# A change to a kernel

A Trainium2 kernel in Tile for eight cores. Each change is traced through the code before it is run; then its result is given, and at the end why.

## The inputs

From the reference program:

~~~python
D_MODEL = 2048
BATCH = 1
SEQ = 256
DEPTH = 1
D_FF = 5504
SSD_D_INNER = 2048
SSD_HEAD_DIM = 64
SSD_HEADS = SSD_D_INNER // SSD_HEAD_DIM
SSD_GROUPS = 4
SSD_HEADS_PER_GROUP = SSD_HEADS // SSD_GROUPS
SSD_STATE = 128
SSD_CONV = 4
SSD_CHUNK = 128
SSD_CONV_DIM = SSD_D_INNER + 2 * SSD_GROUPS * SSD_STATE
S5_WIDTH = 1024
S5_GROUP_SIZE = 16
S5_GROUPS = S5_WIDTH // S5_GROUP_SIZE
S5_STATE = 64
OFF_XBC = SSD_D_INNER
OFF_DT = OFF_XBC + SSD_CONV_DIM
OFF_U = OFF_DT + SSD_HEADS
OFF_GATES = OFF_U + S5_WIDTH
IN_COLS = OFF_GATES + 2 * D_MODEL
N_ADA = 9
EPS = 1e-6
kernel_name = "hybrid_ssd_s5_gated_macaron_block"
~~~

The reference program's inputs, by name, type and shape, before any split over the cores:

~~~text
x: bfloat16 [1, 256, 2048]
c: bfloat16 [1, 2048]
w_ada: bfloat16 [1, 2048, 18432]
b_ada: bfloat16 [1, 18432]
norm_ffn1: bfloat16 [1, 2048]
w_ffn1_in: bfloat16 [1, 2048, 11008]
w_ffn1_out: bfloat16 [1, 5504, 2048]
norm_mix: bfloat16 [1, 2048]
w_in: bfloat16 [1, 2048, 10272]
conv_w: bfloat16 [1, 4, 3072]
conv_b: bfloat16 [1, 3072]
dt_bias: bfloat16 [1, 32]
a_log: bfloat16 [1, 32]
d_ssd: bfloat16 [1, 32]
ssd_norm_w: bfloat16 [1, 2048]
w_a_proj: bfloat16 [1, 2048, 2048]
s5_lambda_re: bfloat16 [1, 64, 64]
s5_lambda_im: bfloat16 [1, 64, 64]
s5_b_re: bfloat16 [1, 64, 64, 16]
s5_b_im: bfloat16 [1, 64, 64, 16]
s5_c_re: bfloat16 [1, 64, 16, 64]
s5_c_im: bfloat16 [1, 64, 16, 64]
s5_d: bfloat16 [1, 64, 16]
s5_log_dt: bfloat16 [1, 64]
w_b_glu: bfloat16 [1, 1024, 4096]
w_out: bfloat16 [1, 2048, 2048]
norm_ffn2: bfloat16 [1, 2048]
w_ffn2_in: bfloat16 [1, 2048, 11008]
w_ffn2_out: bfloat16 [1, 5504, 2048]
norm_final: bfloat16 [2048]
~~~

## The kernel

This version passes the check below. Parts that the changes do not touch are left out, as marked.

~~~python
import math
from concourse import mybir
import concourse.bass as bass
import concourse.tile as tile
BF = mybir.dt.bfloat16
F32 = mybir.dt.float32
HF = mybir.dt.float16
I32 = mybir.dt.int32
AF = mybir.ActivationFunctionType
ALU = mybir.AluOpType
AX = ("core_a", "core_b", "hbm")
D = 2048
FF = 5504
FL = 688
FP = 704
EPS = 1e-6
OFF_XBC = 2048
OFF_DT = 5120
OFF_U = 5152
OFF_G = 6176
MAGIC = 12582912.0
TWO_PI = 6.2831850
HID_S = 1.0 / 64
SND_S = 1.0 / 16
XG_S = 1.0 / 16
DEPTH = 3
# ... lines 27 to 49 left out
def kernel(tc, ins, outs):
    nc = tc.nc
    out = outs[0]
    V, S, G, T = nc.vector, nc.scalar, nc.gpsimd, nc.tensor
    pid = nc.partition_id()
    pid_g = pid // 2
    def spdma(o, i):
        return nc.sync.dma_start(out=o, in_=i)
    big = []
    def wdma(o, i, after=None):
        d = nc.sync.dma_start(out=o, in_=i)
        if len(big) >= DEPTH:
            tc.add_manual_dep(d.ins, big[-DEPTH].ins.name,
                              mybir.DependencyInfo(mybir.DependencyClass.Sync, mybir.DependencyReason.DATA),
                              reason="bounded queue")
        big.append(d)
        return d
# ... lines 67 to 73 left out
    ):
        def tmp(shape, dt, name, tag="tmp", bufs=5):
            return act.tile(shape, dt, name=name, tag=tag, bufs=bufs)
        def small(shape, dt, name):
            return cst.tile(shape, dt, name=name)
        def acc(name, shape=(128, 512), dt=F32):
            return psp.tile(list(shape), dt, name=name, tag="acc", bufs=5)
        def msc(name, shape=(128, 512), dt=F32):
            return psp.tile(list(shape), dt, name=name, tag="msc", bufs=3)
        RS = rcv.tile([128, 8, 2, 256], HF, name="RS")
        R1 = rcv.tile([128, 8, 2, 258], HF, name="R1")
        R2 = rcv.tile([128, 8, 2, 258], HF, name="R2")
        mods1 = rcv.tile([128, 8, 4], F32, name="mods1")
        ssg = [rcv.tile([128, 8, 2], F32, name=f"ssg{i}") for i in range(4)]
# ... lines 88 to 93 left out
        with coll as cc:
            sem_i = [0]
            def bcast(o, i, acq=None, **pat):
                s = cc.sems[sem_i[0]]
                sem_i[0] += 1
                inc = cc.remote_dma_broadcast_einops(o, i, remote_sem=s, **pat)
                cc.wait_inc(s, 16, acquire=[o if acq is None else acq])
            ident = small([128, 128], BF, "ident")
            ones_bf = small([128, 128], BF, "ones_bf")
# ... lines 103 to 116 left out
            spdma(prA[0:16, :], ins["c"][0].rearrange("(k p) -> k p", p=128))
            spdma(prA[34:36, :], ins["norm_ffn1"][0].rearrange("(k p) -> k p", p=128))
            wdma(xt[0][:], ins["x"][0, 0:128, :])
            bv = ins["b_ada"][0].rearrange("(m d) -> m d", d=2048)
            for h in range(2):
                spdma(prA[16 + 9 * h:25 + 9 * h, :], bv[:, bass.ds(pid * 256 + 128 * h, 128)])
            wadav = ins["w_ada"][0].rearrange("(k p) c -> p k c", p=128)
            def load_ada(m):
                ts_ = []
                for q in range(2):
                    t = wts.tile([128, 8, 256], BF, name=f"ada{m}_{q}", tag="ada", bufs=4)
                    for e in range(2):
                        wdma(t[:, 4 * e:4 * e + 4, :],
                             wadav[:, 8 * q + 4 * e:8 * q + 4 * e + 4, bass.ds(pid * 256 + 2048 * m, 256)])
                    ts_.append(t)
                return ts_
            def load_ffn_in(w, nm, hook=None):
                wv = w[0].rearrange("(k p) c -> p k c", p=128)
                ts_ = []
                for q in range(4):
                    t = wts.tile([128, 4, 1440], BF, name=f"{nm}_{q}", tag="big", bufs=6)
                    G.memset(t[:, :, FL:FP], 0.0)
                    for e in range(2):
                        for ab in range(2):
                            wdma(t[:, 2 * e:2 * e + 2, 752 * ab:752 * ab + FL],
                                 wv[:, 4 * q + 2 * e:4 * q + 2 * e + 2, bass.ds(pid * FL + FF * ab, FL)])
                            if hook:
                                hook()
                    V.tensor_copy(t[:, :, 704:752], t[:, :, 1392:1440])
                    ts_.append(t)
                return ts_
            def load_ffn_out(w, nm):
                t = wts.tile([128, 6, 2048], BF, name=nm, tag="outw", bufs=1)
                wv = w[0, 0:640, :].rearrange("(k p) c -> p k c", p=128)
                for q in range(5):
                    for e in range(2):
                        wdma(t[:, q, 1024 * e:1024 * e + 1024], wv[:, q, 1024 * e:1024 * e + 1024])
                wdma(t[0:48, 5, :], w[0, 640:688, :])
                return t
            wada = {}
            wada[1] = load_ada(1)
            wada[0] = load_ada(0)
            wdma(xt[1][:], ins["x"][0, 128:256, :])
            xsl = tmp([128, 2, 256], BF, "xsl")
            spdma(xsl[:], ins["x"][0].rearrange("(t p) d -> p t d", p=128)[:, :, bass.ds(pid * 256, 256)])
            prB = small([49, 128], BF, "prB")
            rowsB = {}
            cur = [0]
            pend = []
            def prow(key, n, src):
                rowsB[key] = cur[0]
                pend.append((prB[cur[0]:cur[0] + n, :], src))
                cur[0] += n
# ... lines 170 to 202 left out
            pend_i = iter(pend)
            def hook():
                for _ in range(2):
                    nxt = next(pend_i, None)
                    if nxt is not None:
                        spdma(*nxt)
# ... lines 209 to 216 left out
            modc = small([128, 9, 2], F32, "modc")
            def ada_mod(m):
                ps = msc(f"psm{m}", (128, 2))
                for h in range(2):
                    for k in range(16):
                        T.matmul(ps[:, h:h + 1], lhsT=wada[m][k // 8][:, k % 8, 128 * h:128 * h + 128],
                                 rhs=c_act[:, k:k + 1], start=(k == 0), stop=(k == 15))
                for h in range(2):
                    V.tensor_tensor(out=modc[:, m, h:h + 1], in0=ps[:, h:h + 1],
                                    in1=colA[:, 16 + 9 * h + m:17 + 9 * h + m], op=ALU.add)
            def gain(name, norm_col, m):
                g = small([128, 2], F32, name)
                V.scalar_tensor_tensor(out=g[:], in0=modc[:, m, :], scalar=1.0, in1=norm_col,
                                       op0=ALU.add, op1=ALU.mult)
                return g
# ... lines 232 to 254 left out
            xres = act.tile([128, 2, 256], F32, name="xres", tag="xf", bufs=2)
# ... lines 256 to 267 left out
            h1 = act.tile([128, 16, 256], HF, name="h1", tag="h", bufs=1)
# ... lines 269 to 275 left out
            V.tensor_copy(colB[:, 0:nB], psB[:, 0:nB])
            def cB(key, n=1):
                return colB[:, rowsB[key]:rowsB[key] + n]
            s5r = tmp([4, 3, 128], F32, "s5r")
# ... lines 280 to 298 left out
            def s4(name):
                return small([128, 4], F32, name)
            def tt(o, a, b, op):
                V.tensor_tensor(out=o, in0=a, in1=b, op=op)
            def ts(o, a, s1, s2, o0, o1):
                V.tensor_scalar(out=o, in0=a, scalar1=s1, scalar2=s2, op0=o0, op1=o1)
            def wrap(o, a, scratch):
                ts(scratch, a, MAGIC, -MAGIC, ALU.add, ALU.add)
                tt(o, a, scratch, ALU.subtract)
# ... lines 308 to 402 left out
                            channel_multiplier=-1, compare_op=ALU.is_ge, fill=0.0)
            def ffn1_in(h, w_in, fillers):
                hid = act.tile([128, 6, 256], HF, name="hid1", tag="hid", bufs=1)
                pss = [(acc if j < 5 else msc)(f"pf1_{j}", (128, 2, 256)) for j in range(6)]
                def group(j, q):
                    for ab in range(2 if j < 5 else 1):
                        c0 = 752 * ab + 128 * j
                        for k in range(4 * q, 4 * q + 4):
                            T.matmul(pss[j][:, ab, :], lhsT=w_in[q][:, k % 4, c0:c0 + 128], rhs=h[:, k, :],
                                     start=(k == 0 and ab == 0), stop=(k == 15), skip_group_check=True)
                for q in range(3):
                    for j in range(6):
                        group(j, q)
                for j in range(6):
                    group(j, 3)
                    sa = tmp([128, 256], F32, f"sa1_{j}", tag="sa", bufs=3)
                    if j < 5:
                        S.activation(out=sa[:], in_=pss[j][:, 0, :], func=AF.Silu)
                        V.scalar_tensor_tensor(out=hid[:, j, :], in0=pss[j][:, 1, :], scalar=HID_S, in1=sa[:],
                                               op0=ALU.mult, op1=ALU.mult)
                    else:
                        S.activation(out=sa[64:112, :], in_=pss[j][0:48, 0, :], func=AF.Silu)
                        V.scalar_tensor_tensor(out=hid[0:48, j, :], in0=pss[j][64:112, 0, :], scalar=HID_S,
                                               in1=sa[64:112, :], op0=ALU.mult, op1=ALU.mult)
                    if j in fillers:
                        fillers[j]()
                return hid
            KORD = [2 * r + hf for hf in range(2) for r in range(8)]
            def ffn2_in(R, w_in, rs_fn):
                hid = act.tile([128, 6, 256], HF, name="hid2", tag="hid", bufs=1)
                rst = None
                for j in range(6):
                    pair = []
                    for ab in range(2 if j < 5 else 1):
                        ps = acc(f"pf2_{j}{ab}", (128, 257))
                        c0 = 752 * ab + 128 * j
                        for n, k in enumerate(KORD):
                            T.matmul(ps[:], lhsT=w_in[k // 4][:, k % 4, c0:c0 + 128], rhs=R[:, k // 2, k % 2, 0:257],
                                     start=(n == 0), stop=(n == 15))
                        pair.append(ps)
                    if rst is None:
                        rst = rs_fn()
                    sa = tmp([128, 256], F32, f"sa2_{j}", tag="sa", bufs=3)
                    ta = tmp([128, 256], F32, f"ta2_{j}", tag="ta", bufs=2)
                    bi = tmp([128, 2], F32, f"bi2_{j}", tag="bi", bufs=3)
                    if j < 5:
                        pa, pb = pair[0][:, 0:256], pair[1][:, 0:256]
                        V.tensor_copy(bi[:, 0:1], pair[0][:, 256:257])
                        V.tensor_scalar(out=bi[:, 1:2], in0=pair[1][:, 256:257], scalar1=HID_S, scalar2=None, op0=ALU.mult)
                        V.tensor_tensor(out=ta[:], in0=pa, in1=rst[:], op=ALU.mult)
                        S.activation(out=sa[:], in_=ta[:], func=AF.Silu, bias=bi[:, 0:1])
                        tb = tmp([128, 256], F32, f"tb2_{j}", tag="ta", bufs=2)
                        V.scalar_tensor_tensor(out=tb[:], in0=pb, scalar=HID_S, in1=rst[:], op0=ALU.mult, op1=ALU.mult)
                        V.scalar_tensor_tensor(out=hid[:, j, :], in0=tb[:], scalar=bi[:, 1:2], in1=sa[:],
                                               op0=ALU.add, op1=ALU.mult)
                    else:
                        ps = pair[0]
                        V.tensor_copy(bi[:, 0:1], ps[:, 256:257])
                        V.tensor_tensor(out=ta[:], in0=ps[:, 0:256], in1=rst[:], op=ALU.mult)
                        V.tensor_scalar(out=ta[64:112, :], in0=ta[64:112, :], scalar1=bi[64:112, 0:1], scalar2=HID_S,
                                        op0=ALU.add, op1=ALU.mult)
                        S.activation(out=sa[64:112, :], in_=ta[0:48, :], func=AF.Silu, bias=bi[0:48, 0:1])
                        V.tensor_tensor(out=hid[0:48, j, :], in0=ta[64:112, :], in1=sa[64:112, :], op=ALU.mult)
                return hid
            def ffn_out(tag, hid, w_out, fill=None):
                for half in range(2):
                    snd = tmp([128, 8, 256], HF, f"snd{tag}{half}")
                    for s2 in range(4):
                        ps = acc(f"po{tag}{half}{s2}", (128, 2, 256))
                        for e in range(2):
                            s = 2 * s2 + e
                            c0 = 256 * s + 128 * half
                            for j in range(6):
                                kk = 128 if j < 5 else 48
                                T.matmul(ps[:, e, :], lhsT=w_out[0:kk, j, c0:c0 + 128], rhs=hid[0:kk, j, :],
                                         start=(j == 0), stop=(j == 5))
                        if s2 % 2 == 0:
                            S.activation(out=snd[:, 2 * s2:2 * s2 + 2, :], in_=ps[:], func=AF.Copy, scale=SND_S / HID_S)
                        else:
                            V.tensor_scalar(out=snd[:, 2 * s2:2 * s2 + 2, :], in0=ps[:], scalar1=SND_S / HID_S,
                                            scalar2=None, op0=ALU.mult)
                    bcast(RS[:, :, half, :], snd[:], rearrange="R p S f -> S p R f")
                    if fill:
                        fill(half)
                sums = []
                for half in range(2):
                    ps = msc(f"pr{tag}{half}", (128, 256))
                    for r in range(8):
                        T.matmul(ps[:], lhsT=ident_h[:], rhs=RS[:, r, half, :], start=(r == 0), stop=(r == 7))
                    sums.append(ps)
                return sums
            hg = small([128, 2], F32, "hg1")
            def fill_a():
                ada_mod(2)
                V.tensor_scalar(out=hg[:], in0=modc[:, 2, :], scalar1=0.5 / SND_S, scalar2=None, op0=ALU.mult)
            wo1 = load_ffn_out(ins["w_ffn1_out"], "wo1")
            for m in (2, 4, 3):
                wada[m] = load_ada(m)
            wi = [wts.tile([128, 4, 1440], BF, name=f"wi_{q}", tag="big", bufs=6) for q in range(4)]
            wiv = ins["w_in"][0].rearrange("(k p) c -> p k c", p=128)
            CU, CB, CC, CX, CDT, CZ, CGA, CGB = 0, 128, 256, 384, 640, 672, 928, 1184
            segs = [
# ... lines 505 to 509 left out
                (CZ, pid * 256, 256),
                (CGA, pid * 256 + OFF_G, 256),
                (CGB, pid * 256 + (OFF_G + 2048), 256),
            ]
            for dst, src, n in segs:
                for q in range(4):
                    wdma(wi[q][:, :, dst:dst + n], wiv[:, 4 * q:4 * q + 4, bass.ds(src, n)])
            hid1 = ffn1_in(h1, wf1, {})
            def fill1(half):
                if half == 0:
                    fill_a()
                    ada_mod(4)
                else:
                    ada_mod(3)
            sums = ffn_out("1", hid1, wo1, fill1)
            wf2 = load_ffn_in(ins["w_ffn2_in"], "wf2")
            mixw = wts.tile([128, 12288], BF, name="mixw", tag="outw", bufs=1)
            wb = mixw[:, 0:4096].rearrange("p (k a c) -> p k a c", k=8, a=2)
            wbv = ins["w_b_glu"][0].rearrange("(k p) c -> p k c", p=128)
            for ab in range(2):
                wdma(wb[:, :, ab, :], wbv[:, :, bass.ds(pid * 256 + 2048 * ab, 256)])
            wa = mixw[:, 4096:8192].rearrange("p (k c) -> p k c", k=16)
            wdma(wa, ins["w_a_proj"][0].rearrange("(k p) c -> p k c", p=128))
            wo = mixw[:, 8192:12288].rearrange("p (k c) -> p k c", k=16)
            wdma(wo, ins["w_out"][0].rearrange("(k p) c -> p k c", p=128))
            def resid(tag, sums, gcol, xprev, gnext):
                xnew = act.tile([128, 2, 256], F32, name=f"x{tag}", tag="xf", bufs=2)
                xg = act.tile([128, 2, 258], HF, name=f"xg{tag}", tag="xg", bufs=3)
                sq = act.tile([128, 2, 256], BF, name=f"sq{tag}", tag="xg", bufs=3)
                for half in range(2):
                    V.scalar_tensor_tensor(out=xnew[:, half, :], in0=sums[half][:], scalar=gcol[:, half:half + 1],
                                           in1=xprev[:, half, :], op0=ALU.mult, op1=ALU.add)
                    S.activation(out=xg[:, half, 0:256], in_=xnew[:, half, :], func=AF.Copy, scale=gnext[:, half:half + 1])
                    V.tensor_tensor(out=sq[:, half, :], in0=xnew[:, half, :], in1=xnew[:, half, :], op=ALU.mult)
                return xnew, xg, sq
            def ss_cols(tag, sq):
                ps = msc(f"pss{tag}", (128, 2))
                for t in range(2):
                    for half in range(2):
                        T.matmul(ps[:, t:t + 1], lhsT=sq[:, half, 128 * t:128 * t + 128], rhs=ones_bf[:, 0:1],
                                 start=(half == 0), stop=(half == 1))
                col = small([128, 2], F32, f"ssc{tag}")
                V.tensor_copy(col[:], ps[:])
                return col
            def exchange(tag, xg, sq, sg, R, m):
                V.tensor_copy(xg[:, :, 256:257], modc[:, m, :].unsqueeze(2))
                V.memset(xg[:, :, 257:258], 0.0)
                for half in range(2):
                    bcast(R[:, :, half, :], xg[:, half, :], repeat="R p f -> S p R f")
                col = ss_cols(tag, sq)
                bcast(sg[:], col[:], repeat="R p f -> S p R f")
                def rs_fn():
                    rc = small([128, 2], F32, f"rc{tag}")
                    V.tensor_reduce(out=rc[:], in_=sg[:].rearrange("p r t -> p t r"), op=ALU.add,
                                    axis=mybir.AxisListType.X)
                    V.tensor_scalar(out=rc[:], in0=rc[:], scalar1=1.0 / D, scalar2=EPS, op0=ALU.mult, op1=ALU.add)
                    G.tensor_tensor(out=rc[:], in0=rc[:], in1=mhalf[:, 0:2], op=ALU.pow)
                    dg = tmp([128, 2, 128], F32, f"dg{tag}", tag="dg", bufs=1)
                    ps = msc(f"psn{tag}", (128, 256))
                    for t in range(2):
                        V.tensor_scalar(out=dg[:, t, :], in0=ident_f[:], scalar1=rc[:, t:t + 1], scalar2=1.0 / XG_S,
                                        op0=ALU.mult, op1=ALU.mult)
                        T.matmul(ps[:, 128 * t:128 * t + 128], lhsT=ones_f[:], rhs=dg[:, t, :], start=True, stop=True)
                    rst = act.tile([128, 256], F32, name=f"rst{tag}", tag="f1k", bufs=2)
                    V.tensor_copy(rst[:], ps[:])
                    return rst
                return rs_fn
            G2 = gain("G2", cB("nmix", 2), 4)
            V.tensor_scalar(out=G2[:], in0=G2[:], scalar1=XG_S, scalar2=None, op0=ALU.mult)
            x1, xg2, sq2 = resid("1", sums, hg, xres, G2)
            rs2 = exchange("2", xg2, sq2, ssg[0], R1, 3)
            rst2 = [None]
            def inproj(name, c0, m=128):
                ps = acc(name, (128, 257))
                for n, k in enumerate(KORD):
                    T.matmul(ps[0:m, :], lhsT=wi[k // 4][:, k % 4, c0:c0 + m], rhs=R1[:, k // 2, k % 2, 0:257],
                             start=(n == 0), stop=(n == 15))
                if rst2[0] is None:
                    rst2[0] = rs2()
                t = tmp([128, 256], F32, "t" + name, tag="ta", bufs=2)
                bi = tmp([128, 2], F32, "bi" + name, tag="bi", bufs=3)
                V.tensor_copy(bi[0:m, 0:1], ps[0:m, 256:257])
                V.tensor_tensor(out=t[0:m, :], in0=ps[0:m, 0:256], in1=rst2[0][0:m, :], op=ALU.mult)
                return t, bi
            tu, bi = inproj("psu", CU)
            mixb = act.tile([128, 4096], BF, name="mixb", tag="h", bufs=1)
# ... lines 596 to 598 left out
            for q in range(2):
                for jj in range(2):
                    ps = msc(f"psbu{q}{jj}", (128, 2, 256))
                    for e in range(2):
                        T.matmul(ps[:, e, :], lhsT=bT[:, q, 2 * jj + e, :], rhs=uT[:], start=True, stop=True)
                    S.copy(out=bu[:, q, 2 * jj:2 * jj + 2, :], in_=ps[:])
            xpad = tmp([128, 4, 259], BF, "xpad")
            V.memset(xpad[:, :, 0:3], 0.0)
            xc = mixb[:, 0:1024].rearrange("p (i f) -> p i f", i=4)
            def conv(i, dg, bias):
                ps = msc(f"pcv{i}", (128, 256))
                for t in range(4):
                    T.matmul(ps[:], lhsT=diag[:, 4 * dg + t, :], rhs=xpad[:, i, t:t + 256], start=(t == 0), stop=(t == 3))
                S.activation(out=xc[:, i, :], in_=ps[:], func=AF.Silu, bias=bias)
            for i, (c0, dg, key) in enumerate(((CB, 2, "cbB"), (CC, 3, "cbC"), (CX, 0, "cb0"), (CX + 128, 1, "cb1"))):
                t, bi = inproj(f"psx_{i}", c0)
                S.activation(out=xpad[:, i, 3:259], in_=t[:], func=AF.Identity, bias=bi[:, 0:1])
                conv(i, dg, cB(key))
            td, bid = inproj("psd", CDT, 4)
            V.tensor_tensor(out=bid[0:4, 1:2], in0=bid[0:4, 0:1], in1=dtbf[:], op=ALU.add)
            BT, CT = xc[:, 0, :], xc[:, 1, :]
            dtv = small([4, 256], F32, "dtv")
            S.activation(out=dtv[:], in_=td[0:4, :], func=AF.Softplus, bias=bid[0:4, 1:2])
            dav = act.tile([4, 256], F32, name="dav", tag="f1k", bufs=2)
# ... lines 623 to 632 left out
            for i in range(2):
                t, bi = inproj(f"psz{i}", CZ + 128 * i)
                S.activation(out=zs[:, i, :], in_=t[:], func=AF.Silu, bias=bi[:, 0:1])
            psCB = msc("psCB", (128, 384))
            T.matmul(psCB[:, 0:256], lhsT=BT[:, 0:128], rhs=CT[:, 0:256], start=True, stop=True)
            T.matmul(psCB[:, 256:384], lhsT=BT[:, 128:256], rhs=CT[:, 128:256], start=True, stop=True)
            cbm = mixb[:, 2048:2432]
# ... lines 640 to 649 left out
            for hp in range(2):
                psS = msc(f"psS{hp}", (128, 2, 256))
                E = tmp([128, 2, 384], F32, f"E{hp}")
# ... lines 653 to 659 left out
                dec = tmp([128, 2, 384], BF, f"dec{hp}")
                S.activation(out=dec[:], in_=E[:], func=AF.Exp)
                V.tensor_tensor(out=dec[:], in0=dec[:], in1=cbm[:].unsqueeze(1).broadcast_to([128, 2, 384]), op=ALU.mult)
                Mt.append(dec)
            yw = small([128, 2, 256], BF, "yw")
            ysq = act.tile([128, 2, 256], BF, name="ysq", tag="xg", bufs=3)
            yv = act.tile([128, 2, 256], F32, name="yv", tag="f2k", bufs=1)
            for i in range(2):
# ... lines 668 to 677 left out
                V.tensor_tensor(out=ysq[:, i, :], in0=yv[:, i, :], in1=yv[:, i, :], op=ALU.mult)
                bcast(R2[:, :, i, 0:256].bitcast(BF), yw[:, i, :], repeat="R p f -> S p R f")
            colz = ss_cols("z", ysq)
            bcast(ssg[2][:], colz[:], repeat="R p f -> S p R f")
            win = tmp([128, 2, 4, 256], BF, "win")
            wt = tmp([128, 2, 4, 256], BF, "wt")
            tt(win[:, 0], bu[:, 0], cosT[:], ALU.mult)
            tt(wt[:, 0], bu[:, 1], sinT[:], ALU.mult)
            tt(win[:, 0], win[:, 0], wt[:, 0], ALU.add)
            tt(win[:, 1], bu[:, 1], cosT[:], ALU.mult)
            tt(wt[:, 1], bu[:, 0], sinT[:], ALU.mult)
            tt(win[:, 1], win[:, 1], wt[:, 1], ALU.subtract)
            wsc = tmp([128, 2, 4, 256], BF, "wsc")
            for q in range(2):
                for j in range(4):
                    V.tensor_tensor_scan(out=wsc[:, q, j, :], data0=mg[:, j:j + 1].broadcast_to([128, 256]),
                                         data1=win[:, q, j, :], initial=0.0, op0=ALU.mult, op1=ALU.add)
            st = tmp([128, 2, 4, 256], BF, "st")
            s2_ = tmp([128, 2, 4, 256], BF, "s2_")
            tt(st[:, 0], wsc[:, 0], cosT[:], ALU.mult)
            tt(s2_[:, 0], wsc[:, 1], sinT[:], ALU.mult)
            tt(st[:, 0], st[:, 0], s2_[:, 0], ALU.subtract)
            tt(st[:, 1], wsc[:, 0], sinT[:], ALU.mult)
            tt(s2_[:, 1], wsc[:, 1], cosT[:], ALU.mult)
            tt(st[:, 1], st[:, 1], s2_[:, 1], ALU.add)
            psyb = msc("psyb", (128, 256))
            for q in range(2):
                for j in range(4):
                    T.matmul(psyb[:], lhsT=cT[:, q, j, :], rhs=st[:, q, j, :], start=(q == 0 and j == 0),
                             stop=(q == 1 and j == 3))
            ybv = act.tile([128, 256], F32, name="ybv", tag="f1k", bufs=2)
# ... lines 709 to 714 left out
            for ab, c0 in ((0, CGA), (1, CGB)):
                for i in range(2):
                    t, bi = inproj(f"psg{ab}{i}", c0 + 128 * i)
                    V.tensor_scalar(out=bi[:, 1:2], in0=bi[:, 0:1], scalar1=0.5, scalar2=None, op0=ALU.mult)
                    S.activation(out=gt[:, ab, i, :], in_=t[:], func=AF.Tanh, scale=0.5, bias=bi[:, 1:2])
            for m in (5, 6, 7, 8):
                wada[m] = load_ada(m)
            for m in (5, 6, 7, 8):
                ada_mod(m)
            hg2 = small([128, 2], F32, "hg2")
            V.tensor_scalar(out=hg2[:], in0=modc[:, 5, :], scalar1=0.5, scalar2=None, op0=ALU.mult)
            hg3 = small([128, 2], F32, "hg3")
            V.tensor_scalar(out=hg3[:], in0=modc[:, 8, :], scalar1=0.5 / SND_S, scalar2=None, op0=ALU.mult)
            G3 = gain("G3", cB("nf2", 2), 7)
            V.tensor_scalar(out=G3[:], in0=G3[:], scalar1=XG_S, scalar2=None, op0=ALU.mult)
            qb = small([128, 2, 256], BF, "qb")
            for i in range(2):
                ps = acc(f"pgl{i}", (128, 2, 256))
                for ab in range(2):
                    for k in range(8):
# ... lines 735 to 760 left out
            yn = act.tile([128, 16, 256], HF, name="yn", tag="h", bufs=1)
            for r in range(8):
                V.tensor_tensor(out=yn[:, 2 * r:2 * r + 2, :], in0=R2[:, r, :, 0:256].bitcast(BF),
                                in1=rgb[:, r // 2, :].unsqueeze(1).broadcast_to([128, 2, 256]), op=ALU.mult)
            mrg = small([128, 2, 256], HF, "mrg")
            m1 = act.tile([128, 2, 256], F32, name="m1", tag="f2k", bufs=1)
            for i in range(2):
                ps = acc(f"ppa{i}", (128, 256))
# ... lines 769 to 771 left out
                V.scalar_tensor_tensor(out=mrg[:, i, :], in0=qb[:, i, :], scalar=0.5, in1=m1[:, i, :],
                                       op0=ALU.mult, op1=ALU.add)
                bcast(R1[:, :, i, 0:256], mrg[:, i, :], repeat="R p f -> S p R f")
            sums2 = []
            for i in range(2):
                ps = acc(f"pwo{i}", (128, 256))
                for k in range(16):
                    T.matmul(ps[:], lhsT=wo[:, k, 128 * i:128 * i + 128], rhs=R1[:, k // 2, k % 2, 0:256],
                             start=(k == 0), stop=(k == 15))
                sums2.append(ps)
            wo2 = load_ffn_out(ins["w_ffn2_out"], "wo2")
            x2, xg3, sq3 = resid("2", sums2, hg2, x1, G3)
            rs3 = exchange("3", xg3, sq3, ssg[1], R2, 6)
            hid2 = ffn2_in(R2, wf2, rs3)
            sums3 = ffn_out("2", hid2, wo2)
            Gf = small([128, 2], F32, "Gf")
            V.tensor_scalar(out=Gf[:], in0=cB("nfin", 2), scalar1=XG_S, scalar2=None, op0=ALU.mult)
            x3, xg4, sq4 = resid("3", sums3, hg3, x2, Gf)
            fin = tmp([128, 2, 256], HF, "fin")
            psF = acc("psF", (128, 2, 256), HF)
            for t in range(2):
                for half in range(2):
# ... lines 794 to 812 left out
~~~

## The check

Each version is built for the chip and then run in the instruction-level simulator with its race detector on. The run must end, and the outputs must be finite and agree with the reference within bounds. A version can fail by a data race, a semaphore race, a deadlock, NaN or inf, wrong values, a read of memory that it has not written, or a refusal by the build. The simulator fills memory that was never written with NaN and refuses most reads of bytes that still belong to an earlier tile. Tile gives a tile its slot at its first write; tiles of one tag take their slots in the order in which the code first writes them, while other ready work may be reordered; a deadlock over slots is found when the kernel is built.

## Change 1, to the kernel above

~~~diff
--- before.py
+++ after.py
@@ -117,6 +117,7 @@
             spdma(prA[0:16, :], ins["c"][0].rearrange("(k p) -> k p", p=128))
             spdma(prA[34:36, :], ins["norm_ffn1"][0].rearrange("(k p) -> k p", p=128))
             wdma(xt[0][:], ins["x"][0, 0:128, :])
+            wdma(xt[1][:], ins["x"][0, 128:256, :])
             bv = ins["b_ada"][0].rearrange("(m d) -> m d", d=2048)
             for h in range(2):
                 spdma(prA[16 + 9 * h:25 + 9 * h, :], bv[:, bass.ds(pid * 256 + 128 * h, 128)])
@@ -131,20 +132,22 @@
                     ts_.append(t)
                 return ts_
             def load_ffn_in(w, nm, hook=None):
+                return list(load_ffn_in_gen(w, nm, hook))
+            def load_ffn_in_gen(w, nm, hook=None):
                 wv = w[0].rearrange("(k p) c -> p k c", p=128)
-                ts_ = []
                 for q in range(4):
                     t = wts.tile([128, 4, 1440], BF, name=f"{nm}_{q}", tag="big", bufs=6)
-                    G.memset(t[:, :, FL:FP], 0.0)
                     for e in range(2):
                         for ab in range(2):
                             wdma(t[:, 2 * e:2 * e + 2, 752 * ab:752 * ab + FL],
                                  wv[:, 4 * q + 2 * e:4 * q + 2 * e + 2, bass.ds(pid * FL + FF * ab, FL)])
                             if hook:
                                 hook()
+                    yield t
+            def pad_ffn_in(ts_):
+                for t in ts_:
+                    V.memset(t[:, :, FL:FP], 0.0)
                     V.tensor_copy(t[:, :, 704:752], t[:, :, 1392:1440])
-                    ts_.append(t)
-                return ts_
             def load_ffn_out(w, nm):
                 t = wts.tile([128, 6, 2048], BF, name=nm, tag="outw", bufs=1)
                 wv = w[0, 0:640, :].rearrange("(k p) c -> p k c", p=128)
@@ -152,11 +155,11 @@
                     for e in range(2):
                         wdma(t[:, q, 1024 * e:1024 * e + 1024], wv[:, q, 1024 * e:1024 * e + 1024])
                 wdma(t[0:48, 5, :], w[0, 640:688, :])
+                wdma(t[48:128, 5, :], w[0, 560:640, :])
                 return t
             wada = {}
             wada[1] = load_ada(1)
             wada[0] = load_ada(0)
-            wdma(xt[1][:], ins["x"][0, 128:256, :])
             xsl = tmp([128, 2, 256], BF, "xsl")
             spdma(xsl[:], ins["x"][0].rearrange("(t p) d -> p t d", p=128)[:, :, bass.ds(pid * 256, 256)])
             prB = small([49, 128], BF, "prB")
@@ -403,6 +406,7 @@
                             channel_multiplier=-1, compare_op=ALU.is_ge, fill=0.0)
             def ffn1_in(h, w_in, fillers):
                 hid = act.tile([128, 6, 256], HF, name="hid1", tag="hid", bufs=1)
+                V.memset(hid[:, 5, :], 0.0)
                 pss = [(acc if j < 5 else msc)(f"pf1_{j}", (128, 2, 256)) for j in range(6)]
                 def group(j, q):
                     for ab in range(2 if j < 5 else 1):
@@ -413,6 +417,7 @@
                 for q in range(3):
                     for j in range(6):
                         group(j, q)
+                    fillers[q]()
                 for j in range(6):
                     group(j, 3)
                     sa = tmp([128, 256], F32, f"sa1_{j}", tag="sa", bufs=3)
@@ -424,22 +429,33 @@
                         S.activation(out=sa[64:112, :], in_=pss[j][0:48, 0, :], func=AF.Silu)
                         V.scalar_tensor_tensor(out=hid[0:48, j, :], in0=pss[j][64:112, 0, :], scalar=HID_S,
                                                in1=sa[64:112, :], op0=ALU.mult, op1=ALU.mult)
-                    if j in fillers:
-                        fillers[j]()
                 return hid
             KORD = [2 * r + hf for hf in range(2) for r in range(8)]
-            def ffn2_in(R, w_in, rs_fn):
+            def ffn2_tools(R, w_in):
+                pf = {}
+                def part(j, ab, half):
+                    if half == 0:
+                        pf[j, ab] = acc(f"pf2_{j}{ab}", (128, 257))
+                    c0 = 752 * ab + 128 * j
+                    for r in range(8):
+                        k = 2 * r + half
+                        T.matmul(pf[j, ab][:], lhsT=w_in[k // 4][:, k % 4, c0:c0 + 128], rhs=R[:, r, half, 0:257],
+                                 start=(half == 0 and r == 0), stop=(half == 1 and r == 7))
+                return pf, part
+            EARLY = [(0, 0), (0, 1), (1, 0), (1, 1), (2, 0)]
+            def ffn2_in(pf, part, rs_fn):
                 hid = act.tile([128, 6, 256], HF, name="hid2", tag="hid", bufs=1)
+                V.memset(hid[:, 5, :], 0.0)
                 rst = None
+                for j, ab in EARLY:
+                    part(j, ab, 1)
                 for j in range(6):
                     pair = []
                     for ab in range(2 if j < 5 else 1):
-                        ps = acc(f"pf2_{j}{ab}", (128, 257))
-                        c0 = 752 * ab + 128 * j
-                        for n, k in enumerate(KORD):
-                            T.matmul(ps[:], lhsT=w_in[k // 4][:, k % 4, c0:c0 + 128], rhs=R[:, k // 2, k % 2, 0:257],
-                                     start=(n == 0), stop=(n == 15))
-                        pair.append(ps)
+                        if (j, ab) not in pf:
+                            part(j, ab, 0)
+                            part(j, ab, 1)
+                        pair.append(pf[j, ab])
                     if rst is None:
                         rst = rs_fn()
                     sa = tmp([128, 256], F32, f"sa2_{j}", tag="sa", bufs=3)
@@ -473,7 +489,7 @@
                             s = 2 * s2 + e
                             c0 = 256 * s + 128 * half
                             for j in range(6):
-                                kk = 128 if j < 5 else 48
+                                kk = 128
                                 T.matmul(ps[:, e, :], lhsT=w_out[0:kk, j, c0:c0 + 128], rhs=hid[0:kk, j, :],
                                          start=(j == 0), stop=(j == 5))
                         if s2 % 2 == 0:
@@ -484,19 +500,18 @@
                     bcast(RS[:, :, half, :], snd[:], rearrange="R p S f -> S p R f")
                     if fill:
                         fill(half)
-                sums = []
-                for half in range(2):
+                def sum_half(half):
                     ps = msc(f"pr{tag}{half}", (128, 256))
                     for r in range(8):
                         T.matmul(ps[:], lhsT=ident_h[:], rhs=RS[:, r, half, :], start=(r == 0), stop=(r == 7))
-                    sums.append(ps)
-                return sums
+                    return ps
+                return sum_half
             hg = small([128, 2], F32, "hg1")
             def fill_a():
                 ada_mod(2)
                 V.tensor_scalar(out=hg[:], in0=modc[:, 2, :], scalar1=0.5 / SND_S, scalar2=None, op0=ALU.mult)
             wo1 = load_ffn_out(ins["w_ffn1_out"], "wo1")
-            for m in (2, 4, 3):
+            for m in (2, 4):
                 wada[m] = load_ada(m)
             wi = [wts.tile([128, 4, 1440], BF, name=f"wi_{q}", tag="big", bufs=6) for q in range(4)]
             wiv = ins["w_in"][0].rearrange("(k p) c -> p k c", p=128)
@@ -511,37 +526,31 @@
                 (CGA, pid * 256 + OFF_G, 256),
                 (CGB, pid * 256 + (OFF_G + 2048), 256),
             ]
-            for dst, src, n in segs:
+            for si, (dst, src, n) in enumerate(segs):
+                if si == 5:
+                    wada[3] = load_ada(3)
                 for q in range(4):
                     wdma(wi[q][:, :, dst:dst + n], wiv[:, 4 * q:4 * q + 4, bass.ds(src, n)])
-            hid1 = ffn1_in(h1, wf1, {})
+            pad_ffn_in(wf1)
+            hid1 = ffn1_in(h1, wf1, [lambda: None, lambda: None, fill_a])
+            ada_mod(4)
             def fill1(half):
-                if half == 0:
-                    fill_a()
-                    ada_mod(4)
-                else:
+                if half == 1:
                     ada_mod(3)
-            sums = ffn_out("1", hid1, wo1, fill1)
-            wf2 = load_ffn_in(ins["w_ffn2_in"], "wf2")
+            sum1 = ffn_out("1", hid1, wo1, fill1)
+            wf2g = load_ffn_in_gen(ins["w_ffn2_in"], "wf2")
+            wf2 = [next(wf2g), next(wf2g)]
             mixw = wts.tile([128, 12288], BF, name="mixw", tag="outw", bufs=1)
             wb = mixw[:, 0:4096].rearrange("p (k a c) -> p k a c", k=8, a=2)
             wbv = ins["w_b_glu"][0].rearrange("(k p) c -> p k c", p=128)
             for ab in range(2):
                 wdma(wb[:, :, ab, :], wbv[:, :, bass.ds(pid * 256 + 2048 * ab, 256)])
+            for m in (5, 6):
+                wada[m] = load_ada(m)
             wa = mixw[:, 4096:8192].rearrange("p (k c) -> p k c", k=16)
             wdma(wa, ins["w_a_proj"][0].rearrange("(k p) c -> p k c", p=128))
             wo = mixw[:, 8192:12288].rearrange("p (k c) -> p k c", k=16)
             wdma(wo, ins["w_out"][0].rearrange("(k p) c -> p k c", p=128))
-            def resid(tag, sums, gcol, xprev, gnext):
-                xnew = act.tile([128, 2, 256], F32, name=f"x{tag}", tag="xf", bufs=2)
-                xg = act.tile([128, 2, 258], HF, name=f"xg{tag}", tag="xg", bufs=3)
-                sq = act.tile([128, 2, 256], BF, name=f"sq{tag}", tag="xg", bufs=3)
-                for half in range(2):
-                    V.scalar_tensor_tensor(out=xnew[:, half, :], in0=sums[half][:], scalar=gcol[:, half:half + 1],
-                                           in1=xprev[:, half, :], op0=ALU.mult, op1=ALU.add)
-                    S.activation(out=xg[:, half, 0:256], in_=xnew[:, half, :], func=AF.Copy, scale=gnext[:, half:half + 1])
-                    V.tensor_tensor(out=sq[:, half, :], in0=xnew[:, half, :], in1=xnew[:, half, :], op=ALU.mult)
-                return xnew, xg, sq
             def ss_cols(tag, sq):
                 ps = msc(f"pss{tag}", (128, 2))
                 for t in range(2):
@@ -551,11 +560,25 @@
                 col = small([128, 2], F32, f"ssc{tag}")
                 V.tensor_copy(col[:], ps[:])
                 return col
-            def exchange(tag, xg, sq, sg, R, m):
-                V.tensor_copy(xg[:, :, 256:257], modc[:, m, :].unsqueeze(2))
-                V.memset(xg[:, :, 257:258], 0.0)
+            def resid(tag, sum_half, gcol, xprev, gnext, m=None, sg=None, R=None, between=None):
+                xnew = act.tile([128, 2, 256], F32, name=f"x{tag}", tag="xf", bufs=2)
+                xg = act.tile([128, 2, 258], HF, name=f"xg{tag}", tag="xg", bufs=3)
+                sq = act.tile([128, 2, 256], BF, name=f"sq{tag}", tag="xg", bufs=3)
+                if R is not None:
+                    V.tensor_copy(xg[:, :, 256:257], modc[:, m, :].unsqueeze(2))
+                    V.memset(xg[:, :, 257:258], 0.0)
                 for half in range(2):
-                    bcast(R[:, :, half, :], xg[:, half, :], repeat="R p f -> S p R f")
+                    ps = sum_half(half)
+                    V.scalar_tensor_tensor(out=xnew[:, half, :], in0=ps[:], scalar=gcol[:, half:half + 1],
+                                           in1=xprev[:, half, :], op0=ALU.mult, op1=ALU.add)
+                    S.activation(out=xg[:, half, 0:256], in_=xnew[:, half, :], func=AF.Copy, scale=gnext[:, half:half + 1])
+                    if R is not None:
+                        bcast(R[:, :, half, :], xg[:, half, :], repeat="R p f -> S p R f")
+                    V.tensor_tensor(out=sq[:, half, :], in0=xnew[:, half, :], in1=xnew[:, half, :], op=ALU.mult)
+                    if half == 0 and between:
+                        between()
+                if R is None:
+                    return xnew, xg, sq
                 col = ss_cols(tag, sq)
                 bcast(sg[:], col[:], repeat="R p f -> S p R f")
                 def rs_fn():
@@ -573,17 +596,31 @@
                     rst = act.tile([128, 256], F32, name=f"rst{tag}", tag="f1k", bufs=2)
                     V.tensor_copy(rst[:], ps[:])
                     return rst
-                return rs_fn
+                return xnew, rs_fn
             G2 = gain("G2", cB("nmix", 2), 4)
             V.tensor_scalar(out=G2[:], in0=G2[:], scalar1=XG_S, scalar2=None, op0=ALU.mult)
-            x1, xg2, sq2 = resid("1", sums, hg, xres, G2)
-            rs2 = exchange("2", xg2, sq2, ssg[0], R1, 3)
+            PROJ = [CU, CB, CC, CDT, CX, CX + 128, CZ, CZ + 128, CGA, CGA + 128, CGB, CGB + 128]
+            pj = {}
+            def proj_part(c0, half):
+                m = 4 if c0 == CDT else 128
+                if half == 0:
+                    pj[c0] = acc(f"pj{c0}", (128, 257))
+                for r in range(8):
+                    k = 2 * r + half
+                    T.matmul(pj[c0][0:m, :], lhsT=wi[k // 4][:, k % 4, c0:c0 + m], rhs=R1[:, r, half, 0:257],
+                             start=(half == 0 and r == 0), stop=(half == 1 and r == 7))
+            def proj_first():
+                for c0 in PROJ[0:5]:
+                    proj_part(c0, 0)
+            x1, rs2 = resid("1", sum1, hg, xres, G2, 3, ssg[0], R1, proj_first)
+            for c0 in PROJ[0:5]:
+                proj_part(c0, 1)
             rst2 = [None]
             def inproj(name, c0, m=128):
-                ps = acc(name, (128, 257))
-                for n, k in enumerate(KORD):
-                    T.matmul(ps[0:m, :], lhsT=wi[k // 4][:, k % 4, c0:c0 + m], rhs=R1[:, k // 2, k % 2, 0:257],
-                             start=(n == 0), stop=(n == 15))
+                if c0 not in pj:
+                    proj_part(c0, 0)
+                    proj_part(c0, 1)
+                ps = pj[c0]
                 if rst2[0] is None:
                     rst2[0] = rs2()
                 t = tmp([128, 256], F32, "t" + name, tag="ta", bufs=2)
@@ -602,6 +639,36 @@
                     for e in range(2):
                         T.matmul(ps[:, e, :], lhsT=bT[:, q, 2 * jj + e, :], rhs=uT[:], start=True, stop=True)
                     S.copy(out=bu[:, q, 2 * jj:2 * jj + 2, :], in_=ps[:])
+            win = tmp([128, 2, 4, 256], BF, "win")
+            wt = tmp([128, 2, 4, 256], BF, "wt")
+            wsc, st, s2_ = bu, win, wt
+            def scan(q, j):
+                V.tensor_tensor_scan(out=wsc[:, q, j, :], data0=mg[:, j:j + 1].broadcast_to([128, 256]),
+                                     data1=win[:, q, j, :], initial=0.0, op0=ALU.mult, op1=ALU.add)
+            s5_steps = [
+                lambda: tt(win[:, 0], bu[:, 0], cosT[:], ALU.mult),
+                lambda: tt(wt[:, 0], bu[:, 1], sinT[:], ALU.mult),
+                lambda: tt(win[:, 0], win[:, 0], wt[:, 0], ALU.add),
+                lambda: tt(win[:, 1], bu[:, 1], cosT[:], ALU.mult),
+                lambda: tt(wt[:, 1], bu[:, 0], sinT[:], ALU.mult),
+                lambda: tt(win[:, 1], win[:, 1], wt[:, 1], ALU.subtract),
+            ]
+            s5_steps += [lambda q=q, j=j: scan(q, j) for q in range(2) for j in range(4)]
+            s5_steps += [
+                lambda: tt(st[:, 0], wsc[:, 0], cosT[:], ALU.mult),
+                lambda: tt(s2_[:, 0], wsc[:, 1], sinT[:], ALU.mult),
+                lambda: tt(st[:, 0], st[:, 0], s2_[:, 0], ALU.subtract),
+                lambda: tt(st[:, 1], wsc[:, 0], sinT[:], ALU.mult),
+                lambda: tt(s2_[:, 1], wsc[:, 1], cosT[:], ALU.mult),
+                lambda: tt(st[:, 1], st[:, 1], s2_[:, 1], ALU.add),
+            ]
+            s5_it = iter(s5_steps)
+            def s5_go(n):
+                for _ in range(n):
+                    f = next(s5_it, None)
+                    if f is None:
+                        return
+                    f()
             xpad = tmp([128, 4, 259], BF, "xpad")
             V.memset(xpad[:, :, 0:3], 0.0)
             xc = mixb[:, 0:1024].rearrange("p (i f) -> p i f", i=4)
@@ -614,6 +681,7 @@
                 t, bi = inproj(f"psx_{i}", c0)
                 S.activation(out=xpad[:, i, 3:259], in_=t[:], func=AF.Identity, bias=bi[:, 0:1])
                 conv(i, dg, cB(key))
+                s5_go(3)
             td, bid = inproj("psd", CDT, 4)
             V.tensor_tensor(out=bid[0:4, 1:2], in0=bid[0:4, 0:1], in1=dtbf[:], op=ALU.add)
             BT, CT = xc[:, 0, :], xc[:, 1, :]
@@ -633,6 +701,7 @@
             for i in range(2):
                 t, bi = inproj(f"psz{i}", CZ + 128 * i)
                 S.activation(out=zs[:, i, :], in_=t[:], func=AF.Silu, bias=bi[:, 0:1])
+            s5_go(4)
             psCB = msc("psCB", (128, 384))
             T.matmul(psCB[:, 0:256], lhsT=BT[:, 0:128], rhs=CT[:, 0:256], start=True, stop=True)
             T.matmul(psCB[:, 256:384], lhsT=BT[:, 128:256], rhs=CT[:, 128:256], start=True, stop=True)
@@ -661,6 +730,7 @@
                 S.activation(out=dec[:], in_=E[:], func=AF.Exp)
                 V.tensor_tensor(out=dec[:], in0=dec[:], in1=cbm[:].unsqueeze(1).broadcast_to([128, 2, 384]), op=ALU.mult)
                 Mt.append(dec)
+            s5_go(2)
             yw = small([128, 2, 256], BF, "yw")
             ysq = act.tile([128, 2, 256], BF, name="ysq", tag="xg", bufs=3)
             yv = act.tile([128, 2, 256], F32, name="yv", tag="f2k", bufs=1)
@@ -679,27 +749,7 @@
                 bcast(R2[:, :, i, 0:256].bitcast(BF), yw[:, i, :], repeat="R p f -> S p R f")
             colz = ss_cols("z", ysq)
             bcast(ssg[2][:], colz[:], repeat="R p f -> S p R f")
-            win = tmp([128, 2, 4, 256], BF, "win")
-            wt = tmp([128, 2, 4, 256], BF, "wt")
-            tt(win[:, 0], bu[:, 0], cosT[:], ALU.mult)
-            tt(wt[:, 0], bu[:, 1], sinT[:], ALU.mult)
-            tt(win[:, 0], win[:, 0], wt[:, 0], ALU.add)
-            tt(win[:, 1], bu[:, 1], cosT[:], ALU.mult)
-            tt(wt[:, 1], bu[:, 0], sinT[:], ALU.mult)
-            tt(win[:, 1], win[:, 1], wt[:, 1], ALU.subtract)
-            wsc = tmp([128, 2, 4, 256], BF, "wsc")
-            for q in range(2):
-                for j in range(4):
-                    V.tensor_tensor_scan(out=wsc[:, q, j, :], data0=mg[:, j:j + 1].broadcast_to([128, 256]),
-                                         data1=win[:, q, j, :], initial=0.0, op0=ALU.mult, op1=ALU.add)
-            st = tmp([128, 2, 4, 256], BF, "st")
-            s2_ = tmp([128, 2, 4, 256], BF, "s2_")
-            tt(st[:, 0], wsc[:, 0], cosT[:], ALU.mult)
-            tt(s2_[:, 0], wsc[:, 1], sinT[:], ALU.mult)
-            tt(st[:, 0], st[:, 0], s2_[:, 0], ALU.subtract)
-            tt(st[:, 1], wsc[:, 0], sinT[:], ALU.mult)
-            tt(s2_[:, 1], wsc[:, 1], cosT[:], ALU.mult)
-            tt(st[:, 1], st[:, 1], s2_[:, 1], ALU.add)
+            s5_go(100)
             psyb = msc("psyb", (128, 256))
             for q in range(2):
                 for j in range(4):
@@ -717,16 +767,11 @@
                     t, bi = inproj(f"psg{ab}{i}", c0 + 128 * i)
                     V.tensor_scalar(out=bi[:, 1:2], in0=bi[:, 0:1], scalar1=0.5, scalar2=None, op0=ALU.mult)
                     S.activation(out=gt[:, ab, i, :], in_=t[:], func=AF.Tanh, scale=0.5, bias=bi[:, 1:2])
-            for m in (5, 6, 7, 8):
+            ada_mod(5)
+            ada_mod(6)
+            wf2 += list(wf2g)
+            for m in (7, 8):
                 wada[m] = load_ada(m)
-            for m in (5, 6, 7, 8):
-                ada_mod(m)
-            hg2 = small([128, 2], F32, "hg2")
-            V.tensor_scalar(out=hg2[:], in0=modc[:, 5, :], scalar1=0.5, scalar2=None, op0=ALU.mult)
-            hg3 = small([128, 2], F32, "hg3")
-            V.tensor_scalar(out=hg3[:], in0=modc[:, 8, :], scalar1=0.5 / SND_S, scalar2=None, op0=ALU.mult)
-            G3 = gain("G3", cB("nf2", 2), 7)
-            V.tensor_scalar(out=G3[:], in0=G3[:], scalar1=XG_S, scalar2=None, op0=ALU.mult)
             qb = small([128, 2, 256], BF, "qb")
             for i in range(2):
                 ps = acc(f"pgl{i}", (128, 2, 256))
@@ -762,6 +807,14 @@
             for r in range(8):
                 V.tensor_tensor(out=yn[:, 2 * r:2 * r + 2, :], in0=R2[:, r, :, 0:256].bitcast(BF),
                                 in1=rgb[:, r // 2, :].unsqueeze(1).broadcast_to([128, 2, 256]), op=ALU.mult)
+            ada_mod(7)
+            ada_mod(8)
+            hg2 = small([128, 2], F32, "hg2")
+            V.tensor_scalar(out=hg2[:], in0=modc[:, 5, :], scalar1=0.5, scalar2=None, op0=ALU.mult)
+            hg3 = small([128, 2], F32, "hg3")
+            V.tensor_scalar(out=hg3[:], in0=modc[:, 8, :], scalar1=0.5 / SND_S, scalar2=None, op0=ALU.mult)
+            G3 = gain("G3", cB("nf2", 2), 7)
+            V.tensor_scalar(out=G3[:], in0=G3[:], scalar1=XG_S, scalar2=None, op0=ALU.mult)
             mrg = small([128, 2, 256], HF, "mrg")
             m1 = act.tile([128, 2, 256], F32, name="m1", tag="f2k", bufs=1)
             for i in range(2):
@@ -772,21 +825,24 @@
                 V.scalar_tensor_tensor(out=mrg[:, i, :], in0=qb[:, i, :], scalar=0.5, in1=m1[:, i, :],
                                        op0=ALU.mult, op1=ALU.add)
                 bcast(R1[:, :, i, 0:256], mrg[:, i, :], repeat="R p f -> S p R f")
-            sums2 = []
-            for i in range(2):
-                ps = acc(f"pwo{i}", (128, 256))
-                for k in range(16):
+            def sum2(i):
+                ps = msc(f"pwo{i}", (128, 256))
+                for k in KORD:
                     T.matmul(ps[:], lhsT=wo[:, k, 128 * i:128 * i + 128], rhs=R1[:, k // 2, k % 2, 0:256],
                              start=(k == 0), stop=(k == 15))
-                sums2.append(ps)
+                return ps
+            pad_ffn_in(wf2)
+            pf, part = ffn2_tools(R2, wf2)
+            def ffn2_first():
+                for j, ab in EARLY:
+                    part(j, ab, 0)
+            x2, rs3 = resid("2", sum2, hg2, x1, G3, 6, ssg[1], R2, ffn2_first)
             wo2 = load_ffn_out(ins["w_ffn2_out"], "wo2")
-            x2, xg3, sq3 = resid("2", sums2, hg2, x1, G3)
-            rs3 = exchange("3", xg3, sq3, ssg[1], R2, 6)
-            hid2 = ffn2_in(R2, wf2, rs3)
-            sums3 = ffn_out("2", hid2, wo2)
+            hid2 = ffn2_in(pf, part, rs3)
+            sum3 = ffn_out("2", hid2, wo2)
             Gf = small([128, 2], F32, "Gf")
             V.tensor_scalar(out=Gf[:], in0=cB("nfin", 2), scalar1=XG_S, scalar2=None, op0=ALU.mult)
-            x3, xg4, sq4 = resid("3", sums3, hg3, x2, Gf)
+            x3, xg4, sq4 = resid("3", sum3, hg3, x2, Gf)
             fin = tmp([128, 2, 256], HF, "fin")
             psF = acc("psF", (128, 2, 256), HF)
             for t in range(2):
~~~

### Trace

**Step 1. Hunks in order.**
- `xt[1]` load moves ahead of the ada loads.
- - The body of `load_ffn_in` becomes a generator, `load_ffn_in_gen`. Its pad (columns 688:704 and 704:752) moves to `pad_ffn_in`, on VectorE instead of GpSimd.
- `load_ffn_out` also fills partitions 48:128 of chunk 5.
- `hid[:, 5, :]` is zeroed in both FFNs and `kk` becomes 128.
- Fillers of `ffn1_in` now run after passes q = 0, 1, 2.
- `ffn2_in` is split into `part(j, ab, half)`, with five `acc` tiles opened early.
- `ffn_out` returns `sum_half`.
- ada loads (tag "ada", bufs=4) move: 3 inside `segs`, 5 and 6 between the `mixw` loads, 7 and 8 after the rest of `wf2`.
- `resid` and `exchange` merge, sending each half at once, with a `between` callback.
- `proj_part`/`pj` open five projections early.
- S5 steps are spread through the SSD code, with `wsc, st, s2_ = bu, win, wt`.
- `ada_mod` 5 to 8 are respread. `sum2` uses `msc` and `KORD`. `wo2` loads after `resid`.

**Step 2. Padding.** For j = 5, `c0 = 640` and the matmul reads 640:768. Columns 640:688 are from the DMA, 688:704 from the memset, 704:752 from the copy of 1392:1440, and 752:768 from the second DMA. `pad_ffn_in(wf1)` is traced before `ffn1_in`, and `pad_ffn_in(wf2)` before `ffn2_first`. Every column is written before its first read.

**Step 3. K widened to 128.** Could unwritten rows give NaN? `wdma(t[48:128, 5, :], w[0, 560:640, :])` is 80 rows onto 80 partitions with finite weights. `V.memset(hid[:, 5, :], 0.0)` precedes the write to `hid[0:48, j, :]`, so partitions 48:128 stay zero and contribute 0. The row range lies inside the 0:640 already read. This closes on those two lines.

**Step 4. Tag "ada".** Load order is 1, 0, 2, 4, 3, 5, 6, 7, 8, two tiles each, so two blocks are live. 3 waits for `ada_mod(2)`, now the filler after q = 2. That needs block 2, loaded earlier, and one `msc` bank besides `pf1_5` (2 of 3). 5 waits for `ada_mod(4)`, 6 for `ada_mod(3)`, 7 for `ada_mod(5)`, 8 for `ada_mod(6)`; each is traced before the load that waits on it. The wi loads queued behind block 3 are not needed by FFN1, so the sync queue closes no cycle.

**Step 5. Tag "big", bufs=6.** wf1 holds 4, and wi_0 and wi_1 take 2. wi_2 and wi_3 take slots of wf1 tiles released during FFN1. `next(wf2g), next(wf2g)` take the other two wf1 slots. `wf2 += list(wf2g)` follows the last gate projection, when wi is free. Blocks 7 and 8 follow on the queue and wait only on earlier work. `mixw` waits for wo1, and wo2 for the last read of `wo` in `sum2(1)`, which is traced before it.

**Step 6. Early projections.** `PROJ[0:5]` is 0, 128, 256, 640, 384: five `acc` tiles, one bank each, bufs=5. Does an open group lose bits to another's start? The Trainium skill (PSUM) limits a start's clearing to its own bank and written quadrants, and the five are separate banks. Each has `start` only at half 0, r = 0 and `stop` at half 1, r = 7. The sixth tile, 512, is needed at the fourth `psx` call. CU, CB and CC have been consumed by then. The CDT key uses m = 4 in both halves and in `inproj`. `rs2()` needs only `msc`. No cycle.

**Step 7. FFN2.** EARLY takes five `acc` tiles, and `sum2` moved to `msc` so it does not compete. j = 0 consumes (0,0) and (0,1) before (2,1) is opened. (2,1) is absent from `pf`, so both halves are issued. j = 5 has one tile. `ffn2_first` reads only `R2[:, r, 0, 0:257]`, after the half-0 `bcast`; half-1 reads follow the half-1 `bcast`.

**Step 8. `sum2` order.** `KORD` is 0, 2, ..., 14, 1, 3, ..., 15. `start=(k == 0)` falls on the first trip and `stop=(k == 15)` on the last. Correct.

**Step 9. Exchange.** Are columns 256 and 257 of `xg` written before the send? The copy from `modc[:, m, :]` and the memset come before the loop. `modc` 3 comes from `fill1(1)` and 6 from `ada_mod(6)`; G2 uses 4, while G3 and `hg2`/`hg3` use 7, 5 and 8, all earlier in the trace. Each core sends half 0 before anything that needs a peer's half 0, so cores do not wait in a ring. Three semaphores per exchange, as before. The library's readiness handshake is not printed. `ysq`, `xg` and `sq` keep their order in tag "xg".

**Step 10. S5 aliasing.** There are 6 + 8 + 6 = 20 steps. Steps 1 to 6 read `bu`; scans 7 to 14 write `bu` from `win`; 15 writes `win[:, 0]` after both q scans have read; 16 writes `wt[:, 0]`; 17 subtracts. Steps 18 to 20 use `wsc` = `bu`, which no step overwrites after 14. `s5_go` runs 12, then 4, then 2, then the rest, and `psyb` comes after `s5_go(100)`. Values are unchanged.

**Step 11. Tag "tmp", bufs=5.** This is the tight place. The declaration of `bu` is left out; take it as a "tmp" tile. In the dec loop `bu`, `win` and `wt` are held, E0 is fourth and dec0 fifth. E0 frees, E1 takes its slot, and dec1 would be a sixth while E1 and dec0 are live. In written order `bu` is last read at step 19, after the loop that uses dec1. Is that a deadlock?

Steps 17 to 20 read only `wsc`, `st`, `s2_` and the tables, and write `win` and `wt`, which already hold slots. They depend on neither dec1 nor a new tile. The check states that other ready work may be reordered; first writes within a tag keep their order. So 17, 18 and 19 may go ahead on VectorE, `bu` is released, and dec1 takes its slot; step 20 releases `wt`. The wait is therefore not circular on the printed lines.

If left-out `zs` and other tiles also held "tmp" slots here, dec1 might still find no slot; that could be a build deadlock. Those declarations are not printed, so this stays a risk only.

**Step 12. Remaining engines.** The new memsets target SBUF on VectorE, and no GpSimd operand enters PSUM. SBUF gains no tag; three "tmp" tiles disappear. `xf` still alternates xres, x1, x2, x3 over two slots. `hid2`'s memset waits for FFN1's output reads, which finish earlier.

**Step 13. Weighing.** No wrong value, unwritten read or semaphore change was found. The riskiest new accesses are the long-lived `win` and `wt` beside `dec`. They close on steps 17 to 19 being ready work that frees `bu` through `lambda: tt(s2_[:, 1], wsc[:, 1], cosT[:], ALU.mult)`. A slot deadlock through unseen "tmp" tiles is the main alternative. The forecast is a pass.

Verdict before the run: it passes the check (chance of passing: 66 in 100).

### Result

The version passed the check.

## Why change 1 passed

A near version deadlocked:

~~~text
concourse.bass_interp.DeadlockException: Deadlock detected!
Tile wo2_1842 (needed by I-1843, InstDMACopy from kernel.py::60) is waiting for a slot of tag 'outw' of pool 'wts' (bufs=1); all of that tag's slots are held by mixw_1051.
Tile pwo1_1935 (needed by I-1936, InstMatmult from kernel.py::832) is waiting for a slot of tag 'acc' of pool 'ps' (bufs=5); all of that tag's slots are held by pf2_00_1890, pf2_01_1899, pf2_10_1908, pf2_11_1917, pf2_20_1926.
If the tiles on a line above must be live at the same time, raise bufs= for their tag or give some of them another tag.
[cut]
~~~

From that version to this one:

~~~diff
--- before.py
+++ after.py
@@ -670,5 +670,4 @@
                         return
                     f()
-            wf2 += list(wf2g)
             xpad = tmp([128, 4, 259], BF, "xpad")
             V.memset(xpad[:, :, 0:3], 0.0)
@@ -771,4 +770,5 @@
             ada_mod(5)
             ada_mod(6)
+            wf2 += list(wf2g)
             for m in (7, 8):
                 wada[m] = load_ada(m)
@@ -826,7 +826,6 @@
                                        op0=ALU.mult, op1=ALU.add)
                 bcast(R1[:, :, i, 0:256], mrg[:, i, :], repeat="R p f -> S p R f")
-            wo2 = load_ffn_out(ins["w_ffn2_out"], "wo2")
             def sum2(i):
-                ps = acc(f"pwo{i}", (128, 256))
+                ps = msc(f"pwo{i}", (128, 256))
                 for k in KORD:
                     T.matmul(ps[:], lhsT=wo[:, k, 128 * i:128 * i + 128], rhs=R1[:, k // 2, k % 2, 0:256],
@@ -839,4 +838,5 @@
                     part(j, ab, 0)
             x2, rs3 = resid("2", sum2, hg2, x1, G3, 6, ssg[1], R2, ffn2_first)
+            wo2 = load_ffn_out(ins["w_ffn2_out"], "wo2")
             hid2 = ffn2_in(pf, part, rs3)
             sum3 = ffn_out("2", hid2, wo2)
~~~

The tight place is the second residual. `ffn2_first` opens five `acc` tiles (EARLY: `(0, 0)` to `(2, 0)`) between the two halves and holds them until `ffn2_in`, which comes after `sum2(1)`. With bufs=5 no `acc` slot is left for `pwo1`. In the near version `sum2` allocated `acc(f"pwo{i}", (128, 256))`; the message shows `pwo1` waiting while `pf2_00`, `pf2_01`, `pf2_10`, `pf2_11` and `pf2_20` hold all five. Their second halves need half 1 of R2, which comes from `pwo1` itself, so the wait is circular. Here `ps = msc(f"pwo{i}", (128, 256))` draws on the other tag.

The message's other line, `wo2` waiting for the single `outw` slot held by `mixw`, fits the same block: `wo` is a view of `mixw`, and `sum2(1)` still has to read it. In the near version `load_ffn_out` for `wo2` stood before `sum2`; now it follows `resid`, so its traced order agrees with that last read. `wf2 += list(wf2g)` also moved behind the projections that read `wi`. The printed part of the message names no `big` tile, and no run shown makes either of these two moves alone, so whether either was needed is open. The deciding rule follows from the message and the code together: a new tile gets no slot while every slot of its tag is held by tiles that await it.

On a chip. No chip run of this version is shown, and a pass in the simulator leaves that open.

The trace in hindsight. The forecast was right, and step 7 decided it: "`sum2` moved to `msc` so it does not compete"; step 5 has the `wo2` order.

Step 6 is true but incomplete: "The sixth tile, 512, is needed at the fourth `psx` call. CU, CB and CC have been consumed by then." The loop runs CB, CC, CX, CX + 128, so CX is consumed too: four of five slots are freed.

Step 12 is true as far as it goes: "three "tmp" tiles disappear". The diff drops `wsc`, `st` and `s2_`, but tag "tmp" keeps bufs=5, so no space changes; three allocations go.

Step 10 is false in two details: "Steps 1 to 6 read `bu`" does not hold for steps 3 and 6, which read only `win` and `wt`, and "Steps 18 to 20 use `wsc`" does not hold for step 20, which adds `s2_` to `st`. Its conclusion stands. Step 1 is loose on the pad: only the memset moved from GpSimd to VectorE, while the copy was on VectorE already.

Step 11 guessed the tag of `bu` and left `zs` open; the pass settles that no slot deadlock arises there, not the mechanism guessed. The handshake doubt in step 9 ends, for the simulator only.

To carry over. When a change opens accumulation tiles early and holds them across a producer, count the tag's slots against the tiles held, and check that the producer of their remaining input allocates from another tag or that bufs= leaves it a slot.
